# A change to a kernel

A Trainium2 kernel in Tile. Each change is traced through the code before it is run; then its result is given, and at the end why.

## The inputs

From the reference program:

~~~python
D_MODEL = 1024
BATCH = 1
SEQ = 256
DEPTH = 2
N_EVEN = (DEPTH + 1) // 2
N_ODD = DEPTH // 2
POOL_WINDOWS = (2, 4, 8, 16)
POOL_GROUPS = len(POOL_WINDOWS)
POOL_GROUP_DIM = D_MODEL // POOL_GROUPS
SSM_EXPAND = 2
SSM_D_INNER = SSM_EXPAND * D_MODEL
SSM_HEAD_DIM = 64
SSM_N_HEADS = SSM_D_INNER // SSM_HEAD_DIM
SSM_N_GROUPS = 8
SSM_HEADS_PER_GROUP = SSM_N_HEADS // SSM_N_GROUPS
SSM_D_STATE = 128
SSM_CONV = 4
SSM_CHUNK = 128
SSM_BC_DIM = SSM_N_GROUPS * SSM_D_STATE
SSM_CONV_DIM = SSM_D_INNER + 2 * SSM_BC_DIM
SSM_IN_DIM = SSM_D_INNER + SSM_CONV_DIM + SSM_N_HEADS
D_FF_DENSE = 2816
N_EXPERTS = 8
TOP_K = 2
D_FF_EXPERT = 3584
NORM_EPS = 1e-6
SSM_NORM_EPS = 1e-5
DT_MIN = 1e-3
DT_MAX = 1e-1
kernel_name = "hybrid_pool_ssd_moe_trunk"
_drawn_inputs = setup_inputs
def setup_inputs(seed: int = 0) -> dict:
    key = jax.random.key(seed)
    ks = jax.random.split(key, 32)
    f32 = jnp.float32
    def nrm(k, shape, fan_in):
        return jax.random.normal(k, shape, f32) * (fan_in ** -0.5)
    def gain(k, shape):
        return 1.0 + 0.1 * jax.random.normal(k, shape, f32)
    dt0 = jnp.exp(jax.random.uniform(ks[14], (N_ODD, SSM_N_HEADS), f32)
                  * (np.log(DT_MAX) - np.log(DT_MIN)) + np.log(DT_MIN))
    dt_bias = dt0 + jnp.log(-jnp.expm1(-dt0))
    return {
        "x": jax.random.normal(ks[0], (BATCH, SEQ, D_MODEL), f32),
        "pool_norm_w": gain(ks[1], (N_EVEN, D_MODEL)),
        "pool_w": nrm(ks[2], (N_EVEN, POOL_GROUPS, POOL_GROUP_DIM, POOL_GROUP_DIM), POOL_GROUP_DIM),
        "pool_scale": 0.5 + 0.05 * jax.random.normal(ks[3], (N_EVEN, D_MODEL), f32),
        "dense_norm_w": gain(ks[4], (N_EVEN, D_MODEL)),
        "dense_w_gate": nrm(ks[5], (N_EVEN, D_MODEL, D_FF_DENSE), D_MODEL),
        "dense_w_up": nrm(ks[6], (N_EVEN, D_MODEL, D_FF_DENSE), D_MODEL),
        "dense_w_down": nrm(ks[7], (N_EVEN, D_FF_DENSE, D_MODEL), D_FF_DENSE),
        "ssd_norm_w": gain(ks[8], (N_ODD, D_MODEL)),
        "ssd_w_in": nrm(ks[9], (N_ODD, D_MODEL, SSM_IN_DIM), D_MODEL),
        "ssd_conv_w": 0.5 * jax.random.normal(ks[10], (N_ODD, SSM_CONV, SSM_CONV_DIM), f32),
        "ssd_conv_b": 0.02 * jax.random.normal(ks[11], (N_ODD, SSM_CONV_DIM), f32),
        "ssd_dt_bias": dt_bias,
        "ssd_a_log": jnp.log(jax.random.uniform(ks[12], (N_ODD, SSM_N_HEADS), f32, 1.0, 16.0)),
        "ssd_d": gain(ks[13], (N_ODD, SSM_N_HEADS)),
        "ssd_gate_norm_w": gain(ks[15], (N_ODD, SSM_D_INNER)),
        "ssd_w_out": nrm(ks[16], (N_ODD, SSM_D_INNER, D_MODEL), SSM_D_INNER),
        "moe_norm_w": gain(ks[17], (N_ODD, D_MODEL)),
        "moe_w_router": nrm(ks[18], (N_ODD, D_MODEL, N_EXPERTS), D_MODEL),
        "moe_w_gate": nrm(ks[19], (N_ODD, N_EXPERTS, D_MODEL, D_FF_EXPERT), D_MODEL),
        "moe_w_up": nrm(ks[20], (N_ODD, N_EXPERTS, D_MODEL, D_FF_EXPERT), D_MODEL),
        "moe_w_down": nrm(ks[21], (N_ODD, N_EXPERTS, D_FF_EXPERT, D_MODEL), D_FF_EXPERT),
        "final_norm_w": gain(ks[22], (D_MODEL,)),
    }
def setup_inputs(seed=0):
    import zlib
    import numpy as np
    out = dict(_drawn_inputs(seed))
    spreads = {}
    factors = {}
    for name, (base, spread) in spreads.items():
        noise = np.random.default_rng([zlib.crc32(name.encode()), seed]).standard_normal(out[name].shape)
        drawn = base * np.exp(spread * noise) if base else spread * noise
        out[name] = __import__('jax').numpy.asarray(drawn.astype(out[name].dtype))
    for name, factor in factors.items():
        out[name] = (out[name] * factor).astype(out[name].dtype)
    return out
~~~

## The kernel

This version passes the check below. Parts that the changes do not touch are left out, as marked.

~~~python
from contextlib import ExitStack
import concourse.bass as bass
import concourse.tile as tile
from concourse import mybir
from concourse._compat import with_exitstack
F32 = mybir.dt.float32
F32R = mybir.dt.float32r
BF16 = mybir.dt.bfloat16
I32 = mybir.dt.int32
AF = mybir.ActivationFunctionType
ALU = mybir.AluOpType
AX = mybir.AxisListType
P = 128
D = 1024
T = 256
WINDOWS = (2, 4, 8, 16)
NFD = 11
NPAIR = 4
NE = 8
NFB = 7
NEG = -1e30
C_PN, C_GN, C_CB, C_CW, C_DTB, C_AL, C_MN, C_RT = 0, 8, 24, 56, 184, 185, 186, 194
C_ID = 258
C_IOTA, C_INV, C_TRI8 = C_ID + 128, C_ID + 256, C_ID + 320
NCOL = C_ID + 384
# ... lines 26 to 32 stand in the diff
class Stream:
    def __init__(self, nc, unit, chunks):
        self.nc, self.chunks = nc, chunks
        self.pools, self.of, self.cur, self.total, self.clock = [], {}, [], 0, 0
        self.add_pool(unit, NU)
        self.nd = self.ns = self.nu = 0
        self.raw, self.parts = {}, {}
        self.used = self.live = self.reserve = 0
        self.look = 2
        self.pool_every = 0
    def add_pool(self, pool, n):
        self.pools.append((pool, [0] * n))
        self.total += n
    def get(self, shape, dt=F32):
# ... lines 47 to 49 left out
        times.pop(0)
        t = pool.tile(shape, dt, tag="u", name="u")
        self.of[id(t)] = (t, times)
        return t
    def put(self, *tiles):
        for t in tiles:
            self.clock += 1
            self.of.pop(id(t))[1].append(self.clock)
            self.used -= 1
    def pump(self, to=1 << 30):
        while self.nd < min(len(self.chunks), to):
            if self.total - self.used <= max(0, self.look + 1 - self.live) + 1 + self.reserve:
                break
            src, scale = self.chunks[self.nd]
            t = self.get([P, src.shape[-1]])
# ... lines 65 to 67 left out
    def ahead(self, to):
        while self.ns < min(to, len(self.chunks)):
            i = self.ns
            src, scale = self.chunks[i]
            n = src.shape[-1]
            if i not in self.raw:
                self.pump(i + 1)
            raw = self.raw.pop(i)
            hi, lo = self.get([P, n], F32R), self.get([P, n], F32R)
            for p, s in enumerate(range(0, n, D)):
                c = slice(s, s + D)
                if scale is None:
                    self.nc.scalar.activation(hi[:, c], raw[:, c], AF.Copy)
                    on_pool = p == 1 and self.pool_every and i % self.pool_every == 0
                    eng = self.nc.gpsimd if on_pool else self.nc.vector
                    eng.tensor_sub(lo[:, c], raw[:, c], hi.bitcast(F32)[:, c])
                else:
                    w = scale[s // D]
# ... lines 86 to 93 left out
    def next(self, k, look=None):
        self.ahead(self.nu + 1 + (self.look if look is None else look))
        hi, lo = self.parts.pop(self.nu)
        self.cur.append((hi, lo))
        self.nu += 1
        return (hi.rearrange("p (k f) -> p k f", k=k), lo.rearrange("p (k f) -> p k f", k=k))
    def done(self, n=1):
        for _ in range(n):
            self.put(*self.cur.pop(0))
        self.live -= n
        self.pump()
@with_exitstack
def trunk_kernel(ctx, tc, x, cols, bands, cbf, rows, dskip, poolw, dgate, dup, ddown, wdt, wxbc, wz, wout,
                 mgate, mup, mdown, out, stop=None):
    nc = tc.nc
    cst = ctx.enter_context(tc.tile_pool(name="cst", bufs=1))
    unit = ctx.enter_context(tc.tile_pool(name="unit", bufs=NU))
    qp = ctx.enter_context(tc.tile_pool(name="qp", bufs=NQ))
    sm = ctx.enter_context(tc.tile_pool(name="sm", bufs=1))
    psA = ctx.enter_context(tc.tile_pool(name="psA", bufs=4, space=bass.MemoryType.PSUM))
    psB = ctx.enter_context(tc.tile_pool(name="psB", bufs=4, space=bass.MemoryType.PSUM))
    ctx.enter_context(tc.manual_schedule())
    mm, act, dve, pool = nc.tensor.matmul, nc.scalar.activation, nc.vector, nc.gpsimd
    def pa(shape=(P, 512), dt=F32):
        return psA.tile(list(shape), dt, tag="a", name="a")
    def pb(shape=(P, 512), dt=F32):
        return psB.tile(list(shape), dt, tag="b", name="b")
    def q(shape=(P, 512), dt=F32):
        return qp.tile(list(shape), dt, tag="q", name="q")
    small_n = [0]
    def small(shape, dt=F32, bufs=1):
        small_n[0] += 1
        return sm.tile(list(shape), dt, name=f"s{small_n[0]}")
    xs = cst.tile([P, 2, D], F32, name="xs")
    col = cst.tile([P, NCOL], F32, name="col")
    cb = cst.tile([P, NBF], BF16, name="cb")
    rowp = ctx.enter_context(tc.tile_pool(name="rowp", bufs=1))
    def row(i, eng=None, pool=None):
        t = (pool or rowp).tile([P, D], F32, tag="row", name="row")
        (eng or nc.scalar).dma_start(t, bass.AP(tensor=rows.tensor, offset=rows.offset + i * D,
                                                ap=[[0, P], [1, D]]))
        return t
    core_scope = ctx.enter_context(ExitStack())
    padp = core_scope.enter_context(tc.tile_pool(name="padp", bufs=1))
    qap = core_scope.enter_context(tc.tile_pool(name="qap", bufs=NQA))
    def qa(shape=(P, 512), dt=F32):
        return qap.tile(list(shape), dt, tag="qa", name="qa")
    xv = x.rearrange("(t p) d -> p t d", p=P)
    for t in range(2):
        nc.sync.dma_start(xs[:, t], xv[:, t])
    dsk = cst.tile([P, 32], F32, name="dsk")
    chunks = [(poolw, None)]
    order = []
    for f in range(NFD):
        order += [dgate[f], dup[f]]
        if f:
            order.append(ddown[f - 1])
    order.append(ddown[NFD - 1])
    for j in range(NPAIR):
        order += [wz[2 * j], wz[2 * j + 1]] + [wdt] * (j == 0)
        order += [wxbc[8 + j], wxbc[12 + j], wxbc[2 * j], wxbc[2 * j + 1]]
    chunks += [(a, None) for a in order]
    for o in range(8):
        chunks.append((wout[o], [col[:, C_GN + 2 * o + e:C_GN + 2 * o + e + 1] for e in range(2)]))
    nbs = NE * NFB
    def gu(src, b):
        return [(src[b // NFB, b % NFB, h], None) for h in range(2)]
    chunks += gu(mgate, 0) + gu(mup, 0)
    for b in range(nbs):
# ... lines 163 to 168 stand in the diff
    iota1 = col[:, C_IOTA:C_IOTA + P]
    eps6 = cst.tile([P, 1], F32, name="eps6")
    eps5 = cst.tile([P, 1], F32, name="eps5")
    dve.memset(eps6, 1e-6)
    dve.memset(eps5, 1e-5)
    def table(f):
        act(small([P, 1]), eps6, f)
    def mean_square(src, junk, parts, h, on_act=True):
        c = slice(h * 512, (h + 1) * 512)
        if on_act:
            act(junk[:, c], src[:, c], AF.Square, accum_out=parts[:, h:h + 1])
        else:
            dve.scalar_tensor_tensor(junk[:, c], src[:, c], 1.0, src[:, c], op0=ALU.mult, op1=ALU.mult,
                                     accum_out=parts[:, h:h + 1])
    def rstd(parts):
        s1, rs = small([P, 1]), small([P, 1])
        dve.tensor_add(s1, parts[:, 0:1], parts[:, 1:2])
        act(s1, s1, AF.Sqrt, scale=1.0 / D, bias=eps6)
        dve.reciprocal(rs, s1)
        return rs
    def hilo(hi, lo, src):
        act(hi, src, AF.Copy)
        dve.tensor_sub(lo, src, hi.bitcast(F32))
    def norm(t, w, junk, add):
        parts = small([P, 2])
        for h in range(2):
            add(t, h)
            mean_square(xs[:, t], junk, parts, h)
        rs = rstd(parts)
        for h in range(2):
            c = slice(h * 512, (h + 1) * 512)
            dve.scalar_tensor_tensor(junk[:, c], xs[:, t, c], rs, w[:, c], op0=ALU.mult, op1=ALU.mult)
    def norm_T(t, junk, th, tl):
        for kk in range(2):
            ps = pb((P, 4, P))
            for k in range(4):
                nc.tensor.transpose(ps[:, k], junk[:, (4 * kk + k) * P:(4 * kk + k + 1) * P], ident)
            d = (slice(None), slice(4 * kk, 4 * kk + 4), slice(t * P, (t + 1) * P))
            hilo(th[d], tl[d], ps)
    def wst(ps, wh, wl, f, xh, xl, ks):
        n = len(ks)
        for i, k in enumerate(ks):
            c = slice(f * P, (f + 1) * P)
# ... lines 212 to 214 left out
    def rows_mm(acc, lh, ll, wh, wl, start, stop):
        for h in range(2):
            c = slice(h * 512, (h + 1) * 512)
            mm(acc[h], lh, wh[:, c], start=start, stop=False)
            mm(acc[h], lh, wl[:, c], start=False, stop=False)
        for h in range(2):
            c = slice(h * 512, (h + 1) * 512)
            mm(acc[h], ll, wh[:, c], start=False, stop=stop)
# ... lines 223 to 225 left out
    st.look, st.pool_every = 4, 1
# ... lines 227 to 237 left out
    hh, hl = U([P, 2, D], F32R), U([P, 2, D], F32R)
# ... lines 239 to 255 left out
    act(s1, s1, AF.Sqrt, scale=1.0 / D, bias=eps6)
# ... lines 257 to 287 left out
    acc = [[pa(), pa()] for t in range(2)]
# ... lines 289 to 297 left out
    def add_pool(t, h):
        s = slice(h * 512, (h + 1) * 512)
        y = q()
        dve.tensor_mul(y, acc[t][h], w_scale[:, s])
        dve.tensor_add(xs[:, t, s], xs[:, t, s], y)
# ... lines 303 to 319 left out
        ps = pb((P, 2, 256))
# ... lines 321 to 343 left out
    acc = [[pa(), pa()] for t in range(2)]
    def down(f, parts, w=None, ts=(0, 1)):
        dh, dl = w or st.next(2)
# ... lines 347 to 354 left out
    st.look, st.pool_every = 2, 0
    for f in range(NFD):
# ... lines 357 to 360 left out
        hh, hl = q((P, 2, T), F32R), q((P, 2, T), F32R)
# ... lines 362 to 388 left out
    st.reserve = 2
    last = [st.next(2, 2), st.next(2, 2)]
    for i in range(2):
        down(NFD - 2 + i, parts[NFD - 2 + i], last[i], (0,))
    if stop == "dense":
        for i in range(2):
            down(NFD - 2 + i, parts[NFD - 2 + i], last[i], (1,))
# ... lines 396 to 398 left out
        return finish(xs)
    norm(0, w_ssd, xn[:, 0], add_acc)
    down(NFD - 2, parts[NFD - 2], last[0], (1,))
    norm_T(0, xn[:, 0], thz, tlz)
    down(NFD - 1, parts[NFD - 1], last[1], (1,))
    st.done(2)
    norm(1, w_ssd, xn[:, 1], add_acc)
    st.reserve, st.look = 2, 2
    th, tl = thz, tlz
    nega = cst.tile([P, 1], F32, name="nega")
    nc.scalar.dma_start(dsk, bass.AP(tensor=dskip.tensor, offset=dskip.offset, ap=[[0, P], [1, 32]]))
    acs3 = padp.tile([96, T], BF16, name="acs3")
    tmaj = padp.tile([P, 2, P], F32, name="tmaj")
    def dt_part():
        wh, wl = st.next(8)
        dps = pb((P, T))
        wst(dps, wh, wl, 0, th, tl, range(8))
        st.done()
        act(nega, col[:, C_AL:C_AL + 1], AF.Exp)
        pool.tensor_scalar(nega, nega, -1.0, None, op0=ALU.mult)
        v, e, r, s, s2, pz, relu, acs, stk = [qa((P, T)) for _ in range(9)]
        dve.tensor_scalar(v, dps, col[:, C_DTB:C_DTB + 1], None, op0=ALU.add)
        act(e, v, AF.Abs)
        act(e, e, AF.Exp, scale=-1.0)
        act(relu, v, AF.Relu)
        odd = (17, 15, 13, 11, 9, 7, 5, 3)
        kc = small([P, 8])
        for i, k in enumerate(odd):
            pool.memset(kc[:, i:i + 1], 1.0 / k)
        pool.tensor_scalar(r, e, 2.0, None, op0=ALU.add)
        yield
        dve.reciprocal(r, r)
        pool.tensor_mul(s, e, r)
        pool.tensor_mul(s2, s, s)
        pool.tensor_mul(pz, s2, kc[:, 0:1].to_broadcast([P, T]))
        for i in range(1, 8):
            pool.tensor_add(pz, pz, kc[:, i:i + 1].to_broadcast([P, T]))
            pool.tensor_mul(pz, pz, s2)
        pool.tensor_mul(pz, pz, s)
        pool.tensor_add(pz, pz, s)
        pool.tensor_add(pz, pz, pz)
        dt = v
        pool.tensor_add(dt, pz, relu)
        da, one = e, r
        pool.tensor_mul(da, dt, nega.to_broadcast([P, T]))
        pool.memset(one, 1.0)
        yield
        yield
# ... lines 447 to 452 stand in the diff
        for c in range(2):
            l = slice(c * P, (c + 1) * P)
            act(stk[64:96, l], acs[64:96, l], AF.Exp, scale=-1.0, bias=acs[64:96, c * P + 127:c * P + 128])
# ... lines 456 to 479 stand in the diff
    npad = [0]
    def xbc_chunk(ct0):
        wh, wl = st.next(8)
        ps = pb((P, 2, T))
        for c in range(2):
            wst(ps[:, c], wh, wl, c, th, tl, range(8))
        st.done()
        pad = pads[npad[0] % 2]
        npad[0] += 1
        act(pad[:, :, 4:], ps, AF.Copy)
        r = q((P, 2, T))
        w = [[col[:, C_CW + 4 * (ct0 + c) + k:C_CW + 4 * (ct0 + c) + k + 1] for k in range(4)] for c in range(2)]
        bias = [col[:, C_CB + ct0 + c:C_CB + ct0 + c + 1] for c in range(2)]
        act(r[:, 0], ps[:, 0], AF.Identity, scale=w[0][3], bias=bias[0])
        dve.tensor_scalar(r[:, 1], pad[:, 1, 4:], w[1][3], bias[1], op0=ALU.mult, op1=ALU.add)
        for k in range(3):
            for c in range(2):
                dve.scalar_tensor_tensor(r[:, c], pad[:, c, 1 + k:1 + k + T], w[c][k], r[:, c],
                                         op0=ALU.mult, op1=ALU.add)
        return r
    def z_tile(zps, t, i, wh, wl):
        l = slice(t * P, (t + 1) * P)
        for k in range(4):
            a, b = th[:, 4 * i + k, l], tl[:, 4 * i + k, l]
            mm(zps[t], a, wh[:, k], start=i == 0 and k == 0, stop=False)
            mm(zps[t], a, wl[:, k], start=False, stop=False)
            mm(zps[t], b, wh[:, k], start=False, stop=i == 1 and k == 3)
# ... lines 507 to 544 stand in the diff
                for h in range(4):
                    s = B_SEL + 4 * g + h
                    mm(ps[:, h], cb[:96, s:s + 1].to_broadcast([96, P]), acs3[:, c * P:(c + 1) * P],
                       start=False, stop=h == 3)
                w = qa((P, 4, P))
                for h in range(4):
                    act(w[:, h], ps[:, h], AF.Exp, bias=tmaj[:, c, 32 + 4 * g + h:33 + 4 * g + h])
                dve.tensor_mul(w, w, cbp[:, i, c, None, :].to_broadcast([P, 4, P]))
                W[i, c] = w
# ... lines 554 to 595 stand in the diff
    def step(n=1):
        while runs and n:
            try:
                next(runs[0])
            except StopIteration:
                runs.pop(0)
                n += 1
            n -= 1
    for j in range(NPAIR):
        zps = [pb(), pb()]
        if j == 0:
            zw = [st.next(4, 1), st.next(4, 0)]
# ... lines 608 to 610 left out
            free(xn)
# ... lines 612 to 614 left out
            st.done(2)
            dtg = dt_part()
            next(dtg)
        else:
            for i in range(2):
                wh, wl = st.next(4)
                for t in range(2):
                    z_tile(zps, t, i, wh, wl)
                st.done()
                if j == 1:
                    next(dtg, None) if i == 0 else step()
                    st.pool_every = 2
                else:
                    step()
        B = xbc_chunk(16 + 2 * j)
        if j < 2:
            next(dtg, None)
        step()
        C = xbc_chunk(24 + 2 * j)
        sz = [q(), q()]
        for t in range(2):
            act(sz[t], zps[t], AF.Silu)
        act(B, B, AF.Silu)
        act(C, C, AF.Silu)
        step()
        X = []
        for i in range(2):
            X.append(xbc_chunk(4 * j + 2 * i))
            act(X[i], X[i], AF.Silu)
            if j == 0:
                next(dtg, None)
            step()
        runs.append(core(j, B, C, X, sz))
    free(th, tl)
    rtw = col[:, C_RT:C_RT + 64].rearrange("p (k e) -> p k e", k=8)
    pool.tensor_mul(rtw, rtw, col[:, C_MN:C_MN + 8, None].to_broadcast([P, 8, 8]))
    lg = small([P, 2, 8])
    def add_out(t, h):
        s = slice(h * 512, (h + 1) * 512)
        dve.scalar_tensor_tensor(xs[:, t, s], acc[t][h], rgr[:, t:t + 1], xs[:, t, s], op0=ALU.mult, op1=ALU.add)
    def route_x(t, h):
        s = slice(h * 512, (h + 1) * 512)
        xw = q()
        pool.tensor_mul(xw, xs[:, t, s], w_moe[:, s])
        act(hnh[:, t, s], xw, AF.Copy)
        return lambda: dve.tensor_sub(hnl[:, t, s], xw, hnh.bitcast(F32)[:, t, s])
    def route_T(t):
        xT = [q((P, 4, P)), q((P, 4, P))]
        for kk in range(2):
            ps = pa((P, 4, P))
            for k in range(4):
                nc.tensor.transpose(ps[:, k], xs[:, t, (4 * kk + k) * P:(4 * kk + k + 1) * P], ident)
            (act(xT[kk], ps, AF.Copy) if kk else dve.tensor_copy(xT[kk], ps))
        return xT
    def route_l(t, xT):
        lps = pa((P, 8))
        for k in range(8):
            mm(lps, xT[k // 4][:, k % 4], rtw[:, k], start=k == 0, stop=k == 7)
        return lps
    def out_proj(o, w=None, ts=(0, 1)):
        wh, wl = w or st.next(2)
        yh, yl = yT[o // 4]
        for t in ts:
            l = slice(t * P, (t + 1) * P)
            for e in range(2):
                k = (2 * o + e) % 8
# ... lines 681 to 687 stand in the diff
        step(2 if o == 0 else 1)
        if o == 3:
            free(*yT[0])
    step(9)
    core_scope.close()
    st.add_pool(ctx.enter_context(tc.tile_pool(name="unit2", bufs=NU2)), NU2)
    table(AF.Sqrt)
    rg, rgr = small([P, 2]), small([P, 2])
    dve.tensor_reduce(rg, ssq, axis=AX.X, op=ALU.add)
    act(rg, rg, AF.Sqrt, scale=1.0 / 2048, bias=eps5)
    dve.reciprocal(rgr, rg)
    last = [st.next(2, 2), st.next(2, 1)]
    hnh, hnl = U([P, 2, D], F32R), U([P, 2, D], F32R)
    for i in range(2):
        out_proj(6 + i, last[i], (0,))
    sq2 = [small([P, 2]) for t in range(2)]
    junk = [q(), q()]
    for h in range(2):
        add_out(0, h)
        act(junk[0], xs[:, 0, h * 512:(h + 1) * 512], AF.Square, accum_out=sq2[0][:, h:h + 1])
    out_proj(6, last[0], (1,))
    xT = route_T(0)
    lps0 = route_l(0, xT)
    out_proj(7, last[1], (1,))
# ... lines 712 to 714 left out
    for h in range(2):
        add_out(1, h)
        act(junk[1], xs[:, 1, h * 512:(h + 1) * 512], AF.Square, accum_out=sq2[1][:, h:h + 1])
    free(*yT[1])
    st.done(2)
    st.look = 2
    if stop == "ssd":
        return finish(xs)
# ... lines 723 to 725 left out
    wps = pb()
# ... lines 727 to 729 left out
    cgt, ceq = small([P, 2, 8, 8]), small([P, 2, 8, 8])
    other = lg[:, :, None, :].to_broadcast([P, 2, 8, 8])
    own = lg[:, :, :, None].to_broadcast([P, 2, 8, 8])
# ... lines 733 to 735 left out
    dve.tensor_mul(ceq, ceq, tri8[:, None].to_broadcast([P, 2, 8, 8]))
    dve.tensor_add(cgt, cgt, ceq)
    rank = small([P, 2, 8])
    dve.tensor_reduce(rank, cgt, axis=AX.X, op=ALU.add)
    sel = selb = small([P, 2, 8], BF16)
    dve.tensor_scalar(selb, rank, 1.5, None, op0=ALU.is_lt)
    pps = pb((P, 2, 8))
# ... lines 743 to 746 left out
    cps = pb((P, 8))
    mm(cps, ones, selb[:, 0], start=True, stop=False)
    mm(cps, ones, selb[:, 1], start=False, stop=True)
    pos1 = cst.tile([P, 2, 8], F32, name="pos1")
    low[0]()
    dve.tensor_mul(pos1, pps, sel)
    comb = cst.tile([P, 2, 8, 2], F32, name="comb")
    flag = cst.tile([P, 1], I32, name="flag")
    def combine():
        rs2 = [rstd(sq2[t]) for t in range(2)]
        table(AF.Exp)
        top, den, ex = small([P, 2]), small([P, 2]), small([P, 2, 8])
        for t in range(2):
            dve.tensor_scalar(lg[:, t], lg[:, t], rs2[t], None, op0=ALU.mult)
            pool.tensor_copy(comb[:, t, :, 1], rs2[t].to_broadcast([P, 8]))
        dve.tensor_reduce(top, lg, axis=AX.X, op=ALU.max)
        dve.tensor_sub(ex, lg, top[:, :, None].to_broadcast([P, 2, 8]))
        act(ex, ex, AF.Exp)
        dve.tensor_mul(ex, ex, sel)
        dve.tensor_reduce(den, ex, axis=AX.X, op=ALU.add)
        dve.reciprocal(den, den)
        dve.tensor_mul(comb[:, :, :, 0], ex, den[:, :, None].to_broadcast([P, 2, 8]))
        cmx = small([P, 1])
        dve.tensor_reduce(cmx, cps, axis=AX.X, op=ALU.max)
        dve.tensor_scalar(flag, cmx, 128.5, None, op0=ALU.is_gt)
    w_fin = row(4)
    class Pair:
        pass
    def gather(e0, pos):
        pr = Pair()
        pr.D = q((P, 2, 2, P), F32R)
        dve.tensor_tensor(pr.D, iota1[:, None, None, :].to_broadcast([P, 2, 2, P]),
                          pos[:, :, e0:e0 + 2, None].to_broadcast([P, 2, 2, P]), op=ALU.is_equal)
        pr.h, pr.l = U([P, 8, T], F32R), U([P, 8, T], F32R)
        Dv = pr.D.rearrange("p t e s -> p t (e s)")
        if e0 == 0 and pos is pos1:
            low[1]()
            combine()
        yield pr
        for kk in range(4):
            ph, pl = pa((P, 2, T)), pb((P, 2, T))
            for src, ps in ((hnh, ph), (hnl, pl)):
                for k in range(2):
                    c = slice((2 * kk + k) * P, (2 * kk + k + 1) * P)
                    for t in range(2):
                        mm(ps[:, k], src[:, t, c], Dv[:, t], start=t == 0, stop=t == 1)
            act(pr.h[:, 2 * kk:2 * kk + 2], ph, AF.Copy)
            dve.tensor_copy(pr.l[:, 2 * kk:2 * kk + 2], pl)
            yield pr
        ps = pb((P, 2, 2))
        for e in range(2):
            for t in range(2):
                mm(ps[:, e], pr.D.bitcast(F32)[:, t, e], comb[:, t, e0 + e], start=t == 0, stop=t == 1)
        pr.g = small([P, 2, 2])
        dve.tensor_copy(pr.g, ps)
        yield pr
    def transposed_slots(pr, e):
# ... lines 804 to 820 stand in the diff
            act(yh[h], acc[h], AF.Copy, scale=g)
            dve.scalar_tensor_tensor(yl[h], acc[h], g, yh[h].bitcast(F32), op0=ALU.mult, op1=ALU.subtract)
        return yh, yl
    def gmm(ps, pr, e):
        s = slice(e * P, (e + 1) * P)
        for i in range(2):
            wh, wl = st.next(4)
            for k in range(4):
                a, b = pr.h[:, 4 * i + k, s], pr.l[:, 4 * i + k, s]
                mm(ps, a, wh[:, k], start=i == 0 and k == 0, stop=False)
                mm(ps, a, wl[:, k], start=False, stop=False)
                mm(ps, b, wh[:, k], start=False, stop=i == 1 and k == 3)
            st.done()
    pair = {}
    pr = None
    gen = gather(0, pos1)
    for _ in range(5):
        pair[0] = next(gen)
    def G(b):
        ps = pa()
        gmm(ps, pair[b // NFB // 2], b // NFB % 2)
        return ps
    def Gs(b, ps):
        e = b // NFB
        sil = q()
        act(sil, ps, AF.Silu, scale=pair[e // 2].g[:, e % 2, 1:2])
        if b == nbs - 1:
            table(AF.Sqrt)
        return sil
    def Uk(b, sil):
        e = b // NFB
        ps = pa()
        gmm(ps, pair[e // 2], e % 2)
        dve.scalar_tensor_tensor(sil, ps, pair[e // 2].g[:, e % 2, 1:2], sil, op0=ALU.mult, op1=ALU.mult)
        return sil
    def Tr(h):
        ps = pb((P, 4, P))
        for k in range(4):
            nc.tensor.transpose(ps[:, k], h[:, k * P:(k + 1) * P], ident)
# ... lines 860 to 865 stand in the diff
    h = Uk(0, Gs(0, gps))
    pend = hnext = None
    gen = None
    acc = None
    for b in range(nbs):
        e, fb = b // NFB, b % NFB
        if e % 2 == 1 and e + 1 < NE:
            st.reserve = 2 if fb <= NFB - 4 else 0
        if b + 1 < nbs:
            sil = Gs(b + 1, G(b + 1))
        hh, hl = hnext or Tr(h)
        hnext = None
        if pend is not None:
            scatter(*pend)
            pend = None
        if e % 2 == 1 and fb == NFB - 4 and e + 1 < NE:
            gen = gather(e + 1, pos1)
        if gen is not None:
            if fb == NFB - 2:
                for pair[e // 2 + 1] in gen:
                    pass
                gen = None
            else:
                pair[e // 2 + 1] = next(gen)
        if b + 1 < nbs:
            h = Uk(b + 1, sil)
            if (b + 1) % (2 * NFB) == 2 * NFB - 1:
# ... lines 893 to 911 stand in the diff
    with tc.If(more > 0):
        pos2 = small([P, 2, 8])
# ... lines 914 to 923 stand in the diff
                    ps = pa()
                    for i in range(2):
                        w = U([P, 4, 512])
# ... lines 927 to 937 stand in the diff
                for k in range(4):
                    nc.tensor.transpose(ps[:, k], h[:, k * P:(k + 1) * P], ident)
                hT = q((P, 4, P))
                act(hT, ps, AF.Copy)
                for i in range(2):
                    w = U([P, 2, D])
                    nc.sync.dma_start(w.rearrange("p k f -> p (k f)"), mdown[e, fb, i])
# ... lines 945 to 972 stand in the diff
def layout(np, inputs):
    f32 = np.float32
    a = {k: np.asarray(v) for k, v in inputs.items()}
    r = {}
    r["x"] = a["x"].reshape(T, D)
    inv = np.ones((4, 16), f32)
    band = np.zeros((P, 4, 272), f32)
    tt = np.arange(P)[:, None]
    for g, w in enumerate(WINDOWS):
        to = np.arange(T)[None, :]
# ... lines 983 to 986 left out
        m = ((tt <= tt.T) & (tt > tt.T - w)).astype(f32) - np.where(tt == tt.T, w, 0)
# ... lines 988 to 990 left out
    ident = np.eye(P, dtype=f32)
# ... lines 992 to 994 left out
    r["cols"] = np.concatenate([
# ... lines 996 to 1000 left out
        ident, iota1, np.broadcast_to(inv.reshape(1, 64), (P, 64)), tri8], axis=1)
    bf = mybir.dt.np(BF16) if hasattr(mybir.dt, "np") else None
    if bf is None:
# ... lines 1004 to 1009 left out
    r["cbf"] = np.concatenate([ident, negm, tri, np.ones((P, P), f32), sel], axis=1).astype(bf)
    r["rows"] = np.concatenate([a[k].reshape(1, D) for k in
# ... lines 1012 to 1016 left out
    def kd(w, n):
        return w.reshape(n, 2, P, D).transpose(0, 2, 1, 3).reshape(n, P, 2048)
# ... lines 1019 to 1021 left out
    w_in = a["ssd_w_in"].reshape(D, 6176)
# ... lines 1023 to 1033 left out
def kernel(**inputs):
# ... lines 1035 to 1040 left out
    for name in _INS:
        v = np.ascontiguousarray(arrays[name])
        feed[f"in_{name}"] = v
        args.append(nc.dram_tensor(f"in_{name}", v.shape, mybir.dt.from_np(v.dtype), kind="ExternalInput").ap())
    args.append(nc.dram_tensor("out_0", (T, D), F32, kind="ExternalOutput").ap())
# ... lines 1046 to 1049 left out
~~~

## The check

Each version is built for the chip and then run in the instruction-level simulator with its race detector on. The run must end, and the outputs must be finite and agree with the reference within bounds. A version can fail by a data race, a semaphore race, a deadlock, NaN or inf, wrong values, a read of memory that it has not written, or a refusal by the build. The simulator fills memory that was never written with NaN and refuses most reads of bytes that still belong to an earlier tile. Tile gives a tile its slot at its first write; tiles of one tag take their slots in the order in which the code first writes them, while other ready work may be reordered; a deadlock over slots is found when the kernel is built.

## Change 1, to the kernel above

~~~diff
--- before.py
+++ after.py
@@ -26,7 +26,7 @@
 B_ID, B_NEG, B_TRI, B_ONE, B_SEL = 0, 128, 256, 384, 512
 NBF = 544
 NU = 17
-NQ = 13
+NQ = 12
 NQA = 15
 NU2 = 5
 NWARM = 16
@@ -163,6 +163,7 @@
         if b + 1 < nbs:
             chunks += gu(mgate, b + 1) + gu(mup, b + 1)
         chunks += gu(mdown, b)
+    chunks.append(chunks.pop(-3))
     st = Stream(nc, unit, chunks)
     U, free = st.get, st.put
     ident = col[:, C_ID:C_ID + P]
@@ -447,6 +448,14 @@
         for c in range(2):
             l = slice(c * P, (c + 1) * P)
             dve.tensor_tensor_scan(acs[:, l], one[:, l], da[:, l], 0.0, ALU.mult, ALU.add)
+        a1, a2 = qa((P, T), BF16), qa((P, T), BF16)
+        dve.tensor_copy(a1, acs)
+        pool.tensor_sub(s, acs, a1)
+        dve.tensor_copy(acs3[0:32], a1[0:32])
+        dve.tensor_copy(a2, s)
+        pool.tensor_sub(s2, s, a2)
+        dve.tensor_copy(acs3[32:64], a2[32:64])
+        dve.tensor_copy(acs3[64:96], s2[64:96])
         yield
         dve.tensor_copy(stk[0:32], dt[0:32])
         dve.tensor_scalar(stk[32:64], acs[32:64], -1.0, None, op0=ALU.mult)
@@ -456,24 +465,14 @@
         dve.tensor_mul(stk[64:96], stk[64:96], dt[64:96])
         act(stk[96:128], acs[96:128], AF.Exp)
         yield
-        a1, a2 = qa((P, T), BF16), qa((P, T), BF16)
-        dve.tensor_copy(a1, acs)
-        pool.tensor_sub(s, acs, a1)
-        dve.tensor_copy(acs3[0:32], a1[0:32])
-        dve.tensor_copy(a2, s)
-        pool.tensor_sub(s2, s, a2)
-        dve.tensor_copy(acs3[32:64], a2[32:64])
-        dve.tensor_copy(acs3[64:96], s2[64:96])
         ps = pa((P, 2, P))
         for c in range(2):
             nc.tensor.transpose(ps[:, c], stk[:, c * P:(c + 1) * P], ident)
         act(tmaj, ps, AF.Copy)
         yield
-    def hb(what, c, g):
-        o = what * 32 + 4 * g
-        if c is None:
-            return tmaj[:, :, o:o + 4, None].to_broadcast([P, 2, 4, 64])
-        return tmaj[:, c, o:o + 4, None].to_broadcast([P, 4, 64])
+    def hb(what, c, j):
+        o = what * 32 + 8 * j
+        return tmaj[:, c, o:o + 8, None].to_broadcast([P, 8, 64])
     pads = [padp.tile([P, 2, T + 4], F32, name=f"pad{i}") for i in range(2)]
     for p_ in pads:
         pool.memset(p_[:, :, 0:4], 0.0)
@@ -507,38 +506,38 @@
     yT = {}
     ssq = cst.tile([P, 2, NPAIR], F32, name="ssq")
     def core(j, B, C, X, sz):
-        gs = (2 * j, 2 * j + 1)
-        xdt, xd, xde, xts = [], [], [], []
         bps = pa((P, 2, P))
         for i in range(2):
             nc.tensor.transpose(bps[:, i], B[:, i, 0:P], ident)
         bt = qa((P, 2, P))
         act(bt, bps, AF.Copy)
-        for i, g in enumerate(gs):
+        xt = []
+        for c in range(2):
             ps = pa((P, 2, 2, P))
-            for c in range(2):
+            for i in range(2):
                 for s in range(2):
-                    nc.tensor.transpose(ps[:, c, s], X[i][:, s, c * P:(c + 1) * P], ident)
-            xt = qa((P, 2, 4, 64))
-            act(xt.rearrange("p c h d -> p (c h d)"), ps.rearrange("p c s d -> p (c s d)"), AF.Copy)
-            xts.append(xt)
+                    nc.tensor.transpose(ps[:, i, s], X[i][:, s, c * P:(c + 1) * P], ident)
+            xt.append(qa((P, 8, 64)))
+            act(xt[c].rearrange("p h d -> p (h d)"), ps.rearrange("p i s d -> p (i s d)"), AF.Copy)
         cbp = pa((P, 2, 2, P))
         for i in range(2):
             for c in range(2):
                 l = slice(c * P, (c + 1) * P)
                 mm(cbp[:, i, c], B[:, i, l], C[:, i, l], start=True, stop=True)
         yield
-        for xt, g in zip(xts, gs):
-            a, b, e = qa((P, 2, 4, 64)), qa((P, 2, 4, 64)), qa((P, 4, 64))
-            pool.tensor_mul(a, xt, hb(0, None, g))
-            pool.tensor_mul(e, xt[:, 0], hb(2, 0, g))
-            pool.tensor_mul(b, xt, dsk[:, None, 4 * g:4 * g + 4, None].to_broadcast([P, 2, 4, 64]))
-            xdt.append(a)
-            xd.append(b)
-            xde.append(e)
+        xdt, xd = [], []
+        for c in range(2):
+            xdt.append(qa((P, 8, 64)))
+            pool.tensor_mul(xdt[c], xt[c], hb(0, c, j))
+        xde = qa((P, 8, 64))
+        pool.tensor_mul(xde, xt[0], hb(2, 0, j))
+        for c in range(2):
+            xd.append(qa((P, 8, 64)))
+            pool.tensor_mul(xd[c], xt[c], dsk[:, 8 * j:8 * j + 8, None].to_broadcast([P, 8, 64]))
         W = {}
         for c in range(2):
-            for i, g in enumerate(gs):
+            for i in range(2):
+                g = 2 * j + i
                 ps = pa((P, 4, P))
                 mm(ps, cb[:, B_ID:B_ID + P], cb[:, None, B_NEG:B_NEG + P].to_broadcast([P, 4, P]),
                    start=True, stop=False)
@@ -554,42 +553,39 @@
             yield
         sps = pa((P, 2, 256))
         for i in range(2):
-            mm(sps[:, i], bt[:, i], xde[i].rearrange("p h d -> p (h d)"), start=True, stop=True)
+            mm(sps[:, i], bt[:, i], xde[:, 4 * i:4 * i + 4].rearrange("p h d -> p (h d)"), start=True, stop=True)
         S = qa((P, 2, 256))
         act(S, sps, AF.Copy)
-        y = [None, None]
-        yps = pa((P, 2, 4, 64))
+        def diag(c):
+            yps = pa((P, 8, 64))
+            for h in range(8):
+                mm(yps[:, h], W[h // 4, c][:, h % 4], xdt[c][:, h], start=True, stop=True)
+            return yps
+        def gated(c, eng):
+            yf = xd[c].rearrange("p h d -> p (h d)")
+            eng.tensor_mul(yf, yf, sz[c])
+            act(sz[c], yf, AF.Square, accum_out=ssq[:, c, j:j + 1])
+        yps = diag(0)
+        dve.tensor_add(xd[0], xd[0], yps)
+        gated(0, pool)
+        yield
+        ops = pa((P, 8, 64))
         for i in range(2):
-            for h in range(4):
-                mm(yps[:, i, h], W[i, 0][:, h], xdt[i][:, 0, h], start=True, stop=True)
-        y[0] = qa((P, 2, 4, 64))
-        for i in range(2):
-            dve.tensor_add(y[0][:, i], xd[i][:, 0], yps[:, i])
-        yield
-        ops = pa((P, 2, 4, 64))
-        for i in range(2):
-            mm(ops[:, i].rearrange("p h d -> p (h d)"), C[:, i, P:], S[:, i], start=True, stop=True)
-        y[1] = qa((P, 2, 4, 64))
-        for i, g in enumerate(gs):
-            dve.tensor_mul(y[1][:, i], ops[:, i], hb(3, 1, g))
-        yps = pa((P, 2, 4, 64))
-        for i in range(2):
-            for h in range(4):
-                mm(yps[:, i, h], W[i, 1][:, h], xdt[i][:, 1, h], start=True, stop=True)
-        for i in range(2):
-            pool.tensor_add(y[1][:, i], y[1][:, i], xd[i][:, 1])
-            dve.tensor_add(y[1][:, i], y[1][:, i], yps[:, i])
+            mm(ops[:, 4 * i:4 * i + 4].rearrange("p h d -> p (h d)"), C[:, i, P:], S[:, i], start=True, stop=True)
+        yo = qa((P, 8, 64))
+        dve.tensor_mul(yo, ops, hb(3, 1, j))
+        pool.tensor_add(xd[1], xd[1], yo)
+        yps = diag(1)
+        dve.tensor_add(xd[1], xd[1], yps)
+        gated(1, dve)
         yield
         if j % 2 == 0:
             yT[j // 2] = (U([P, 8, T], F32R), U([P, 8, T], F32R))
         yh, yl = yT[j // 2]
         for t in range(2):
-            yf = y[t].rearrange("p i h d -> p (i h d)")
-            pool.tensor_mul(yf, yf, sz[t])
-            act(sz[t], yf, AF.Square, accum_out=ssq[:, t, j:j + 1])
             ps = pa((P, 4, P))
             for k in range(4):
-                nc.tensor.transpose(ps[:, k], yf[:, k * P:(k + 1) * P], ident)
+                nc.tensor.transpose(ps[:, k], xd[t].rearrange("p h d -> p (h d)")[:, k * P:(k + 1) * P], ident)
             d = (slice(None), slice(4 * (j % 2), 4 * (j % 2) + 4), slice(t * P, (t + 1) * P))
             hilo(yh[d], yl[d], ps)
     runs = []
@@ -681,7 +677,7 @@
                 rows_mm(acc[t], yh[:, k, l], yl[:, k, l], wh[:, e], wl[:, e], o == 0 and e == 0, o == 7 and e == 1)
         if w is None:
             st.done()
-    st.reserve, st.look, st.pool_every = 2, 3, 3
+    st.reserve, st.look, st.pool_every = 2, 2, 3
     acc = [[pb(), pb()] for t in range(2)]
     for o in range(6):
         out_proj(o)
@@ -804,17 +800,19 @@
         ps = pb((P, 2, P))
         for t in range(2):
             nc.tensor.transpose(ps[:, t], pr.D.bitcast(F32)[:, t, e], ident)
-        dt = q((P, 2, P), F32R)
+        dt = sm.tile([P, 2, P], F32R, tag="dt", name="dt", bufs=2)
         act(dt, ps, AF.Copy)
         return dt
+    def scatter_part(dt, yh, yl, t, h):
+        ps = pa() if h else pb()
+        mm(ps, dt[:, t], yh[h], start=True, stop=False)
+        mm(ps, dt[:, t], yl[h], start=False, stop=True)
+        s = slice(h * 512, (h + 1) * 512)
+        dve.tensor_add(xs[:, t, s], xs[:, t, s], ps)
     def scatter(dt, yh, yl):
         for t in range(2):
             for h in range(2):
-                ps = pa() if h else pb()
-                mm(ps, dt[:, t], yh[h], start=True, stop=False)
-                mm(ps, dt[:, t], yl[h], start=False, stop=True)
-                s = slice(h * 512, (h + 1) * 512)
-                dve.tensor_add(xs[:, t, s], xs[:, t, s], ps)
+                scatter_part(dt, yh, yl, t, h)
     def gate_out(acc, g):
         yh, yl = [q(dt=F32R), q(dt=F32R)], [q(dt=F32R), q(dt=F32R)]
         for h in range(2):
@@ -860,6 +858,14 @@
         hh, hl = q((P, 4, P), F32R), q((P, 4, P), F32R)
         hilo(hh, hl, ps)
         return hh, hl
+    def D_half(b, i, acc, hh, hl):
+        dh, dl = st.next(2)
+        last = (b, i) == (nbs - 2, 1)
+        for k in range(2):
+            kk = 2 * i + k
+            rows_mm(acc, hh[:, kk], hl[:, kk], dh[:, k], dl[:, k], b % NFB == 0 and kk == 0,
+                    last and k == 1 if b >= nbs - 2 else b % NFB == NFB - 1 and kk == 3)
+        st.done()
     st.reserve = 0
     gps = G(0)
     next(gen)
@@ -893,19 +899,19 @@
                 free(pair[e // 2].h, pair[e // 2].l)
         if fb == 0:
             acc = [pb(), pb()]
+        pr = pair[e // 2]
+        if fb == NFB - 1:
+            dt = transposed_slots(pr, e % 2)
         for i in range(2):
             if b == nbs - 2 and i == 1:
-                hnext = Tr(h)
-            dh, dl = st.next(2)
-            for k in range(2):
-                kk = 2 * i + k
-                rows_mm(acc, hh[:, kk], hl[:, kk], dh[:, k], dl[:, k], fb == 0 and kk == 0, fb == NFB - 1 and kk == 3)
-            st.done()
-        if fb == NFB - 1:
-            pr = pair[e // 2]
-            dt = transposed_slots(pr, e % 2)
+                break
+            D_half(b, i, acc, hh, hl)
+        if b == nbs - 2:
+            held = (b, 1, acc, hh, hl)
+            hnext = Tr(h)
+        if fb == NFB - 1 and b < nbs - 1:
             pend = (dt,) + gate_out(acc, pr.g[:, e % 2, 0:1])
-    scatter(*pend)
+    D_half(*held)
     assert st.nu == len(chunks)
     more = nc.values_load(flag[0:1, 0:1], min_val=0, max_val=1,
                           skip_runtime_bounds_check_because="a comparison's result")
@@ -914,10 +920,10 @@
         dve.tensor_scalar(pos2, pos1, -128.0, None, op0=ALU.add)
         for e in range(NE):
             if e % 2 == 0:
-                for pr in gather(e, pos2):
+                for pr2 in gather(e, pos2):
                     pass
             s = slice((e % 2) * P, (e % 2) * P + P)
-            acc = [pb(), pb()]
+            acc2 = [pa(), pa()]
             for fb in range(NFB):
                 pss = []
                 for src in (mgate, mup):
@@ -927,11 +933,11 @@
                         nc.sync.dma_start(w.rearrange("p k f -> p (k f)"), src[e, fb, i])
                         for k in range(4):
                             kk = 4 * i + k
-                            mm(ps, pr.h.bitcast(F32)[:, kk, s], w[:, k], start=kk == 0, stop=False)
-                            mm(ps, pr.l.bitcast(F32)[:, kk, s], w[:, k], start=False, stop=kk == 7)
+                            mm(ps, pr2.h.bitcast(F32)[:, kk, s], w[:, k], start=kk == 0, stop=False)
+                            mm(ps, pr2.l.bitcast(F32)[:, kk, s], w[:, k], start=False, stop=kk == 7)
                         free(w)
                     pss.append(ps)
-                h, g = q(), pr.g[:, e % 2, 1:2]
+                h, g = q(), pr2.g[:, e % 2, 1:2]
                 act(h, pss[0], AF.Silu, scale=g)
                 dve.scalar_tensor_tensor(h, pss[1], g, h, op0=ALU.mult, op1=ALU.mult)
                 ps = pb((P, 4, P))
@@ -945,28 +951,33 @@
                     for k in range(2):
                         kk = 2 * i + k
                         for hf in range(2):
-                            mm(acc[hf], hT[:, kk], w[:, k, hf * 512:(hf + 1) * 512],
+                            mm(acc2[hf], hT[:, kk], w[:, k, hf * 512:(hf + 1) * 512],
                                start=fb == 0 and kk == 0, stop=fb == NFB - 1 and kk == 3)
                     free(w)
-            dt = transposed_slots(pr, e % 2)
-            scatter(dt, *gate_out(acc, pr.g[:, e % 2, 0:1]))
+            dt2 = transposed_slots(pr2, e % 2)
+            scatter(dt2, *gate_out(acc2, pr2.g[:, e % 2, 0:1]))
             if e % 2:
-                free(pr.h, pr.l)
+                free(pr2.h, pr2.l)
+    table(AF.Sqrt)
     ov = out.rearrange("(t p) d -> p t d", p=P)
     o = U([P, 2, D])
     jk = U([P, 2, D])
-    sq, sd, rs = [[small([P, 1]) for t in range(2)] for _ in range(3)]
-    table(AF.Sqrt)
-    dve.scalar_tensor_tensor(jk[:, 0], xs[:, 0], 1.0, xs[:, 0], op0=ALU.mult, op1=ALU.mult, accum_out=sq[0])
-    pool.tensor_mul(o[:, 1], xs[:, 1], w_fin)
-    act(jk[:, 1], xs[:, 1], AF.Square, accum_out=sq[1])
+    sq = [small([P, 2]) for t in range(2)]
+    yh, yl = gate_out(acc, pr.g[:, 1, 0:1])
     for t in range(2):
-        act(sd[t], sq[t], AF.Sqrt, scale=1.0 / D, bias=eps6)
-        dve.reciprocal(rs[t], sd[t])
-        if t == 0:
-            dve.scalar_tensor_tensor(o[:, 0], xs[:, 0], rs[0], w_fin, op0=ALU.mult, op1=ALU.mult)
-        else:
-            act(o[:, 1], o[:, 1], AF.Copy, scale=rs[1])
+        for h in range(2):
+            scatter_part(dt, yh, yl, t, h)
+            mean_square(xs[:, t], jk[:, t], sq[t], h)
+        if t:
+            pool.tensor_mul(o[:, 1], xs[:, 1], w_fin)
+    for t in range(2):
+        rs = rstd(sq[t])
+        for h in range(2):
+            s = slice(h * 512, (h + 1) * 512)
+            if t == 0:
+                dve.scalar_tensor_tensor(o[:, 0, s], xs[:, 0, s], rs, w_fin[:, s], op0=ALU.mult, op1=ALU.mult)
+            else:
+                act(o[:, 1, s], o[:, 1, s], AF.Copy, scale=rs)
         nc.sync.dma_start(ov[:, t], o[:, t])
 def _columns(v, n):
     return v.reshape(n, P).T
~~~

### Trace

1. Hunks in order.
- `NQ` 13 to 12: tag "q" loses a slot.
- `chunks.append(chunks.pop(-3))`: weight stream order.
- `dt_part`: the `a1`/`a2`/`acs3` block moves ahead of a `yield`.
- `hb` takes pair `j`, 8 heads.
- `core`: `xt`, `xdt`, `xd` per chunk, one `xde`; `y` replaced by `xd` in place and `yo`; `gated` moved earlier. Tags "qa", "a".
- `st.look` 3 to 2.
- `dt` leaves "q" for tag "dt", `bufs=2`; `scatter_part` split out.
- `D_half`: new start and stop flags; half (54,1) held past the loop; the last `scatter` removed.
- `If` block: `pr2`, `dt2`, and `acc2 = [pa(), pa()]` where `pb()` stood.
- Tail: `gate_out`, `scatter_part`, `mean_square`, `rstd` after the `If`.

2. Chunk order. `nbs` = 56. The list ends gate55 ×2, up55 ×2, down54[0], down54[1], down55[0], down55[1]. Index -3 is down54[1]; the new tail is down54[0], down55[0], down55[1], down54[1]. Consumers: b=54 calls `D_half(54,0)` and breaks; b=55 calls (55,0), (55,1); then `D_half(*held)` is (54,1). Order and count agree, so `assert st.nu == len(chunks)` holds.

3. Flags. Expert 7 is b=49..55. `b % NFB == 0 and kk == 0` starts at b=49, kk=0. For `b >= nbs - 2` stop is `last and k == 1`, true only in (54,1), the last issued. For b=48 the else branch gives stop at kk=3. `held` keeps b=54's `hh`, `hl`; `hnext = Tr(h)` transposes `h = Uk(55, ...)` into fresh "q" tiles. The sum over kk is complete.

4. Moved `acs3` block. It reads `acs`, written by the scan just above, and overwrites `s`, `s2`, whose last reads are `pool.tensor_mul(pz, pz, s)` and `pool.tensor_add(pz, pz, s)`, earlier. "qa" then holds at most 9 + 2 = 11 of 15. No `yield` is added or removed.

5. `core` indices. `ps[:, i, s]` holds X[i] chunk s, 128 channels = 2 heads, so `xt[c]` head = 4i + 2s + 0/1, global head 8j + h. `hb` offsets `what*32 + 8j`: for what=3, j=3, columns 120..127 of 128. `dsk[:, 8j:8j+8]` ends at 32. `W[h // 4, c][:, h % 4]` matches group i. `xde` uses chunk 0. `yps` is 8×64 fp32 = 2048 bytes, one bank; each matmul writes its own 64 columns with start and stop, so cleared bits harm nothing. `gated(0, pool)` reads `xd`, `sz`, both SBUF; `ops` and `yps` are read by `dve`. `xd[1]` gets D·x, `yo`, diag, then the gate; the last stage transposes the gated `xd[t]`. Live "qa" in one core: bt, xt×2, xdt×2, xde, xd×2, W×4, S, yo = 14 at most, and `xt` ends before W; 15 suffice. Values agree.

6. "q" at 12. In the SSD loop a pair's B, C, sz×2, X×2 make 6; two pairs overlap at 12, with X and B of the older pair already finished by the `step()` calls. In the expert loop, b=55: held hh/hl, hnext pair, `pr.D`, = 5, and `dt` has left "q". Inside the `If`: `pr.D` is last read by `transposed_slots` at b=55 and `pr.g` is a `small`; `pr2.D`, h, hT, 4 of `gate_out` = 7. The lines 362 to 388 of the dense part are left out; the printed parts fit.

7. "dt" tag. `dt` of expert e is taken at fb=6 and scattered in the next trip; two slots alternate. The last `dt` lives across the `If`, leaving one slot for `dt2`, whose readers in `scatter(dt2, ...)` end before the next `dt2`. No cycle.

8. Tag "b" inside the `If`. `acc = [pb(), pb()]` of expert 7 now stays live until `gate_out(acc, pr.g[:, 1, 0:1])` after the block: 2 of 4 slots. Inside, `gather` uses `pl`, `Tr`-like `ps = pb((P, 4, P))`, `transposed_slots`, each short-lived, one at a time. `cps` is read in `combine()` long before. Two free slots serve.

9. Tag "a" inside the `If`. `acc2` lives over fb=0..6. Each fb takes `ps = pa()` for gate, then for up; `pss[0]` is read by `act(h, pss[0], AF.Silu)`, `pss[1]` by the `dve` product. Slots come at first write: fb=0 gate, up, both released, then `acc2[0]`, `acc2[1]` written. fb=1..6: 2 + 2 = 4 of 4. Does a fifth appear? `scatter_part` with h=1 takes `pa()` after `gate_out` has read `acc2`, with the gate/up tiles gone: 3 at most. Next expert's `gather` takes `ph = pa()` one at a time. Exactly full, no deadlock on count. The `acc2` group: start at fb=0, kk=0 per `hf`, each in its own tile and bank. The Trainium skill, PSUM — Partial Sum Buffer, says a first matmul clears the written-bits of its whole bank; gate/up tiles sit in other banks, and `acc` in "b" has finished accumulating.

10. Tiles across the `If`. `acc`, `dt`, `pr.g` are written before the block and read after it. `pr` is not overwritten because the loop uses `pr2`; `g` and `h` are rebound inside but the tail passes `pr.g[:, 1, 0:1]` directly, expert 7 = pair 3, e%2 = 1. `pr.h`, `pr.l` are freed at b=54 and not read by the tail. The passing version already kept `xs`, `w_fin` across the block; a live PSUM tile across it is new, yet it is an ordinary read after write that Tile orders. Additions into `xs` commute, so expert 7's share after the overflow pass gives the same sum up to rounding.

11. Tail. `gate_out` takes 4 "q". For t=0: `scatter_part(t,h)` finishes `xs[:, 0, half]`, then `mean_square` reads that half into `sq[0][:, h]`; both columns are written before `rstd`. h=0 takes `pb()` while `acc` may hold 2: a slot is free. `pool.tensor_mul(o[:, 1], ...)` follows both halves of t=1 and precedes the scaling `act`. `o[:, 0]` is written in both halves before its DMA. `rstd` divides by D with `eps6`, as before.

12. Space and stream. "q" gives up 2048 bytes per partition; "dt" adds 2 × 2×128×4 = 2048 bytes; `sq` changes by a few smalls. Net near zero. `look` 2 holds fewer units, with `last = [st.next(2, 2), st.next(2, 1)]` unchanged. The stream's `get` lines are left out.

13. Weighing. No fault is certain. The tightest places are tag "a" at 4 of 4 in the `If` and "q" at 12 in the SSD loop, both possible build deadlocks that the counts do not reach. The riskiest new access is `gate_out(acc, pr.g[:, 1, 0:1])` after the block; `acc2 = [pa(), pa()]` closes it by leaving `acc`'s name and banks untouched. The version should pass.

Verdict before the run: it passes the check (chance of passing: 66 in 100).

### Result

The version deadlocked.

~~~text
DeadlockException: Deadlock detected!
Tile b_12501 (needed by I-12493, BassTileConditionalBlock from kernel.py::918) is waiting for a slot of tag 'b' (without tag= or offset=, a tile's tag is its name) of pool 'psB' (bufs=4); only 2 of that tag's slots are held (by b_11758, b_11759), but this control-flow block can't start until as many are free as its body uses.
If the tiles on a line above must be live at the same time, raise bufs= for their tag or give some of them another tag.
  line 1057, in kernel: with tile.TileContext(nc) as tc:
~~~

## Trying a fix

The message says that the block at line 918, `with tc.If(more > 0):`, cannot start: tag "b" has four slots, `b_11758` and `b_11759` hold two, and the body needs more than the two left. The holders are expert 7's `acc = [pb(), pb()]`. The change dropped `scatter(*pend)` and put their only reader, `gate_out(acc, pr.g[:, 1, 0:1])`, after the block. The block waits for slots that only code behind it releases. Step 8 counted tiles live together, but the block claims its slots before it starts. The last `dt` repeats the slip: it holds one of two "dt" slots that `dt2` shares. A repair must finish both before the block. Moving only `gate_out` would carry four "q" tiles across it, so the scatter moves too.

~~~diff
--- before.py
+++ after.py
@@ -913,4 +913,5 @@
             pend = (dt,) + gate_out(acc, pr.g[:, e % 2, 0:1])
     D_half(*held)
+    scatter(dt, *gate_out(acc, pr.g[:, 1, 0:1]))
     assert st.nu == len(chunks)
     more = nc.values_load(flag[0:1, 0:1], min_val=0, max_val=1,
@@ -964,8 +965,6 @@
     jk = U([P, 2, D])
     sq = [small([P, 2]) for t in range(2)]
-    yh, yl = gate_out(acc, pr.g[:, 1, 0:1])
     for t in range(2):
         for h in range(2):
-            scatter_part(dt, yh, yl, t, h)
             mean_square(xs[:, t], jk[:, t], sq[t], h)
         if t:
~~~

The last `acc`, `dt` and the four `gate_out` tiles are all read before the block, so tags "b", "dt" and "q" have no holder waiting behind it. `xs` gets the same additions, and the squares still follow the overflow pass. No tile is added. The remaining risk is a fault that the deadlock hid: `acc2` with the gate and up tiles fills tag "a" at 4 of 4 in the body, and no values have been compared yet. Chance of passing: 85 in 100.

The patched version passed the check.

The pass confirms that reading `acc` before `tc.If` frees the block to start, and that tag "a" at 4 of 4 builds. Moving the scatter, which takes the last `dt` and the four "q" tiles of `gate_out` out of the block's way, came in the same patch, so no run shows whether either was needed. Nor must a repair finish both before the block: the message also offers another tag, which the last `dt` could take. The patch cures the fault for the check; the patched version was not run on a chip. It gives up placing expert 7's `gate_out` and scatter after the block, interleaved with `mean_square`.

## Why change 1 failed

The rule comes from the build's message: a conditional block starts only when as many slots of a tag are free as its body uses. The body makes 100 `pb()` calls, which share the tag's four slots: 4 × 5 in `gather`, plus 8 × (7 + 1 + 2). Before the change, `scatter(*pend)` and its `gate_out` stood ahead of the block and protected these lines.

On a chip. The build stops while the instructions are being ordered, so no program exists and nothing reaches a chip.

The trace in hindsight. Step 8 reached the place, noting that `acc` holds "2 of 4 slots", then closed with "Two free slots serve." Nothing printed supported the assumption that a conditional block takes slots one by one as straight-line code does. The code showed the new condition: tiles of tag "b" written before `tc.If` and read after it, while the body allocates from the same tag.

Step 10 called the crossing "an ordinary read after write" and checked order, not slots. Step 13 held that `acc2 = [pa(), pa()]` closes the risk, though `gather`, `transposed_slots` and `scatter_part` still call `pb()` in the body. It also named tags "a" and "q" as the tightest places and left out "b", the only one of the three with slots held across the block. Step 7's "No cycle" for "dt" rests on the same assumption; with one of two slots held across the block it is likely a second such fault (not run alone), and the patched version does not have it. Step 4 misnames the last read of the old `s2`, which is `pool.tensor_mul(pz, pz, s2)`; that line too comes before the moved block, so the step's conclusion stands.

To carry over. When a change leaves a tile that is written before a `tc.If` block with a reader after it, check whether the body allocates from that tile's tag. As the message puts it, the block can't start until as many slots are free as its body uses, so a count of tiles live at one moment inside the body does not clear it.
